# A change to a kernel

A Trainium2 kernel in raw Bass. Each change is traced through the code before it is run; then its result is given, and at the end why.

## The inputs

From the reference program:

~~~python
D_MODEL = 1024
BATCH = 1
SEQ = 512
DEPTH = 1
N_MIXERS = 2
POOL_EXPAND = 2
D_POOL = POOL_EXPAND * D_MODEL
POOL_WINDOWS = (2, 4, 8, 16)
N_POOL_GROUPS = len(POOL_WINDOWS)
POOL_GROUP = D_POOL // N_POOL_GROUPS
HEAD_DIM = 64
N_HEADS = D_MODEL // HEAD_DIM
N_KV = 4
HPG = N_HEADS // N_KV
D_ATT = N_HEADS * HEAD_DIM
D_KV = N_KV * HEAD_DIM
N_BRANCH = 3
CMP_BLOCK = 32
CMP_STRIDE = 16
CMP_HIDDEN = 4 * HEAD_DIM
SEL_BLOCK = 64
SEL_TOPN = 8
WINDOW = 256
Q_BLOCK = 64
NSA_SPLITS = (D_ATT, D_KV, D_KV, D_KV, D_KV, D_KV, D_KV, D_ATT, N_BRANCH * N_HEADS)
NSA_VALUE_SLOTS = (2, 4, 6)
D_NSA_IN = sum(NSA_SPLITS)
N_POOL_LAYERS = (DEPTH + N_MIXERS - 1) // N_MIXERS
N_NSA_LAYERS = DEPTH // N_MIXERS
DN_ALPHA = (2.0 * DEPTH) ** 0.25
DN_BETA = (8.0 * DEPTH) ** -0.25
LN_EPS = 1e-5
NEG_INF = -1e30
FORCE_SCORE = 1e9
CHUNK = 64
MIX_WIDTH = D_MODEL
CONV_W = MIX_WIDTH // 2
LRU_W = MIX_WIDTH - CONV_W
N_CONV_HEADS = 8
N_LRU_HEADS = 8
CONV_HD = CONV_W // N_CONV_HEADS
def setup_inputs(seed=0):
    out = dict(first_inputs(seed))
    for name, value in second_inputs(seed + 1).items():
        if name != "x":
            out[name + "_2"] = value
    return out
def setup_inputs(seed=0):
    import zlib
    import numpy as np
    out = dict(_drawn_inputs(seed))
    spreads = {}
    factors = {'pool_scale': 8.0,
     'norm1_g_2': 5.534,
     'conv_b_b_2': 3.409,
     'b_r_2': 21.672,
     'b_i_2': 8.0,
     'gn_a_2': 52.439,
     'gn_b_2': 59.463,
     'norm2_g_2': 25.721,
     'final_g_2': 25.55}
    for name, (base, spread) in spreads.items():
        noise = np.random.default_rng([zlib.crc32(name.encode()), seed]).standard_normal(out[name].shape)
        drawn = base * np.exp(spread * noise) if base else spread * noise
        out[name] = __import__('jax').numpy.asarray(drawn.astype(out[name].dtype))
    for name, factor in factors.items():
        out[name] = (out[name] * factor).astype(out[name].dtype)
    return out
~~~

## The kernel

This version passes the check below. Parts that the changes do not touch are left out, as marked.

~~~python
import concourse.bass as bass
from concourse import mybir
from contextlib import ExitStack
P = 128
T = 512
NT = T // P
DM = 1024
KD = DM // P
WINDOWS = (2, 4, 8, 16)
NG = len(WINDOWS)
GC = 4
PAD = 16
# ... lines 13 to 17 left out
NPAIR = 12
ADA_RING = 2
ADA_ACC = 3
WSLOTS = 4
NIN = NG * 8
NWO = 16
NRES = 6
NSEQ = NIN + NWO - NRES
FIRST2 = NIN + NWO
NJ = 4
XR, GR, GCT, XA, GB = range(5)
HEADS = 8
TOPK = 16
NKEYS = 128
DKH = 64
# ... lines 33 to 39 stand in the diff
LOWEST = -3.0e38
C_C, C_SCALE = 0, 8
C_CONVA, C_CONVB = 24, 36
C_CBB, C_BR, C_BI, C_LAM, C_GNA, C_GNB, NPAR = 52, 56, 60, 64, 68, 72, 76
def mixers_and_peer(nc, x, xT, par, ln_g, ln_b, w_in, w_grp, w_out, w_ada, b_ada, norm1, w_in2,
                    w_r, w_i, w_out2, norm2, w_q, keysT, experts, final_g, out):
    f32, u32, f32r = mybir.dt.float32, mybir.dt.uint32, mybir.dt.float32r
    ALU, ACT, AX = mybir.AluOpType, mybir.ActivationFunctionType, mybir.AxisListType
    with ExitStack() as ctx:
        def sb(name, shape, dt=f32):
            return ctx.enter_context(nc.sbuf_tensor(name, shape, dt))
        def sem(name):
            return ctx.enter_context(nc.semaphore(name))
        XRES = (nc.sbuf_base + 31) // 32 * 32
        xres = sb("xres", [P, NT, DM])
        ada = sb("ada", [P, 6, DM])
        LNW = (nc.sbuf_base + 31) // 32 * 32
        lnw = sb("lnw", [P, 2, DM])
        ident = sb("ident", [P, P])
# ... lines 59 to 63 left out
        stats = sb("stats", [P, 17])
        lnst = sb("lnst", [P, NT, 12])
# ... lines 66 to 77 left out
        w_hl = parts("w_hl", 32, WSLOTS - 1, DM)
        w_hl_lnw = nc.alloc_sbuf_tensor_at("w_hl_lnw", [P, 2, DM], f32r, offset=LNW)
        w_hl_top = nc.alloc_sbuf_tensor_at("w_hl_top", [P, 2, DM], f32r, offset=ARENA + 148 * 1024)
# ... lines 81 to 92 left out
        ntmp = view(118.375, DM)
# ... lines 94 to 97 left out
        wres_hl = parts("wres_hl", 76, 4, DM)
        wres2_hl = parts("wres2_hl", 60, NRES - 4, DM)
        h1tmp = view(108, 2 * DM).rearrange("p (a f) -> p a f", a=2)
        junk1 = view(118.375, DM)
        h1T_hl = parts("h1T_hl", 0, KD, T)
        wout2 = view(60, KD * DM).rearrange("p (k f) -> p k f", k=KD)
# ... lines 104 to 108 left out
        xtmp = view(128, DM)
        junk2 = view(151, DM)
        wq = view(0, KD * DM).rearrange("p (k f) -> p k f", k=KD)
        ring = view(32, RING * 2 * DM).rearrange("p (r f) -> p r f", r=RING)
        outb = view(96, DM)
        diag = view(100, RING * P).rearrange("p (r f) -> p r f", r=RING)
        h2 = view(108, (NT + 1) * DM).rearrange("p (t f) -> p t f", t=NT + 1)
        cur = view(132, 2 * NKEYS).rearrange("p (c n) -> p c n", c=2)
        cand = view(133, TOPK * TOPK).rearrange("p (a b) -> p a b", a=TOPK)
        hot = view(134, TOPK * 2 * TOPK).rearrange("p (k c a) -> p k c a", k=TOPK, c=2)
        rest = view(136, 2 * NKEYS)
        gate, dots, acts = (view(137 + 0.125 * i, 2 * TOPK).rearrange("p (e n) -> p e n", e=2) for i in range(3))
        idxf = view(137.5, TOPK)
        keys = view(144, HEADS * NKEYS).rearrange("p (h n) -> p h n", h=HEADS)
        h2T = lnw[:, 0, :].rearrange("p (k f) -> p k f", k=KD)
        qT = ada[:, 0, 0:2 * P].rearrange("p (a t) -> p a t", a=2)
        h2next = ada[:, 1, :]
        h2cur = ada[:, 2, :]
        fing = ada[:, 3, :]
# ... lines 128 to 135 left out
        def raw_of(n):
            if NSEQ <= n < FIRST2:
                i = n - NSEQ
                return view((76 + 8 * i if i < 4 else 60 + 8 * (i - 4)) + 4, DM)
            r = n % WSLOTS
            if r < WSLOTS - 1:
                return view(32 + 8 * r + 4, DM)
            return lnw[:, 1, :] if n < NSEQ else view(152, DM)
# ... lines 144 to 151 left out
        def ada_bank(p):
            if p >= PAIR0[NG]:
                return ps[6 + p - PAIR0[NG]]
            g = max(g for g in range(NG) if PAIR0[g] <= p)
            return ps[4 + p - PAIR0[g]]
        topv = sb("topv", [P, 2, TOPK])
        topi = sb("topi", [P, 2, TOPK], u32)
        topf = sb("topf", [P, 2, TOPK])
        best = sb("best", [P, TOPK])
        bpos = sb("bpos", [P, TOPK], u32)
        ab = sb("ab", [P, TOPK, 2], u32)
        abf = sb("abf", [P, TOPK, 2])
        iota16 = sb("iota16", [P, TOPK])
        top1 = sb("top1", [P, 1])
        esum = sb("esum", [P, 1])
        idx = sb("idx", [P, 2, TOPK], u32)
        ps = [ctx.enter_context(nc.psum_tensor(f"ps{i}", [P, T], f32)) for i in range(8)]
# ... lines 169 to 180 left out
        bd_in, keys_in, wout2_in, wq_in, fing_in = map(sem, ("bd_in", "keys_in", "wout2_in", "wq_in", "fing_in"))
# ... lines 182 to 202 left out
        cx_ready, yb_ready, ya_ready, yT_ready = map(sem, ("cx_ready", "yb_ready", "ya_ready", "yT_ready"))
        v_ready = sem("v_ready")
        tanh_ready = sem("tanh_ready")
        om_ready, om_root = sem("om_ready"), sem("om_root")
        var_ready, row_ready, root_ready = sem("var_ready"), sem("row_ready"), sem("root_ready")
        rn_ready = sem("rn_ready")
        h2n_ready = sem("h2n_ready")
        y2_mm, y2_read, h2_ready, h2_tr, h2T_ready = map(
            sem, ("y2_mm", "y2_read", "h2_ready", "h2_tr", "h2T_ready"))
        q_mm, q_copied, score_mm, score_ready = map(sem, ("q_mm", "q_copied", "score_mm", "score_ready"))
        arr = [sem(f"arr{r}") for r in range(RING)]
        slot_free = sem("slot_free")
        pool_go = sem("pool_go")
        vec_go = sem("vec_go")
        best_ready, exp_ready, idx_ready = map(sem, ("best_ready", "exp_ready", "idx_ready"))
# ... lines 218 to 223 stand in the diff
        @block.sync
        def _(sp):
            def load_chunk(n):
                if n < NSEQ:
                    if n >= WSLOTS:
                        sp.wait_ge(w_mm, n - WSLOTS + 1)
                elif n >= FIRST2 + WSLOTS:
                    sp.wait_ge(w_mm, mm_count(n - WSLOTS))
                if n < NIN:
                    src = w_in[n // 8, n % 8, :, :]
                elif n < FIRST2:
                    src = w_out[n - NIN, :, :]
                else:
                    src = w_in2[(n - FIRST2) // 5, (n - FIRST2) % 5, :, :]
# ... lines 238 to 250 left out
            for t in range(NT):
# ... lines 252 to 263 left out
            sp.wait_ge(yout_mm, NT)
            load_chunk(FIRST2 + WSLOTS - 1)
            sp.wait_ge(bd_zero, 2)
            for e in range(2):
                r = slice(64 * e, 64 * e + 64)
                sp.dma_start(bdr[r, :, r], w_r[e, :, :, :]).then_inc(bd_in, 16)
                sp.dma_start(bdi[r, :, r], w_i[e, :, :, :]).then_inc(bd_in, 16)
            sp.dma_start(keys.rearrange("p h n -> p (h n)"), keysT).then_inc(keys_in, 16)
            for n in range(FIRST2 + WSLOTS, FIRST2 + 5 * NJ):
                load_chunk(n)
                if n == FIRST2 + 6:
                    sp.wait_ge(h1_tr, NT)
# ... lines 276 to 278 left out
            sp.wait_ge(h2_ready, NT)
            sp.dma_start(fing, row_on_all(final_g)).then_inc(fing_in, 16)
            with sp.Fori(0, NT, 1) as t:
                for half in range(2):
                    sp.wait_ge(out_ready, 2 * t + half + 1)
                    c = slice(half * T, (half + 1) * T)
                    sp.dma_start(out[bass.ds(t * P, P), c], outb[:, c]).then_inc(out_stored, 16)
                sp.wait_ge(out_stored, 32 * t + 32)
                sp.sem_inc(outb_free, 1)
        @block.gpsimd
        def _(pool):
            nc.gpsimd.memset(ident[:, :], 0.0).then_inc(consts, 1)
            nc.gpsimd.memset(ones[:, :], 1.0).then_inc(consts, 1)
            nc.gpsimd.iota(iota16[:, :], pattern=[[1, TOPK]], base=0, channel_multiplier=0,
# ... lines 293 to 296 left out
            nc.gpsimd.affine_select(out=ident[:, :], in_=ident[:, :], compare_op=ALU.not_equal, fill=1.0,
# ... lines 298 to 311 left out
            for n in range(6):
                pool.dma_start(ada[:, n, :], row_on_all(b_ada[n * DM:(n + 1) * DM])).then_inc(bada_in, 16)
# ... lines 314 to 322 left out
            pool.wait_ge(yout_mm, NT)
# ... lines 324 to 326 left out
            with pool.Fori(0, STEPS // 2, 1) as i:
                for e in range(2):
                    pool.wait_ge(idx_ready, 2 * i + e + 1)
                    pool.sem_inc(pool_go, 1)
                    for n in range(TOPK):
                        pool.wait_ge(slot_free, 2 * TOPK * i + TOPK * e + n + 1)
                        pool.sem_inc(pool_go, 1)
                        nc.gpsimd.indirect_dma_start(
                            ring[:, n % RING, :], None, experts,
                            bass.IndirectOffsetOnAxis(ap=idx[:, e, n:n + 1], axis=0)).then_inc(arr[n % RING], 16)
        @block.tensor
        def _(pe):
            mm = nc.tensor.matmul
# ... lines 340 to 343 left out
            def chunk_mm(dst, w, x_hl, tok=slice(0, T), x_ready=None):
                for k in range(KD):
# ... lines 346 to 348 left out
                    last = split_mm(dst[:, tok], (w[:, 0, c], w[:, 1, c]), (x_hl[:, k, 0, tok], x_hl[:, k, 1, tok]),
                                    k == 0, k == KD - 1)
                if tok.stop == T:
                    last.then_inc(w_mm, 1)
# ... lines 353 to 358 left out
            for g in range(NG):
# ... lines 360 to 368 left out
                for d in range(GC):
                    for c in range(GC):
# ... lines 371 to 373 left out
                        last = split_mm(ps[d][:, :], (wgrp_hi[:, c, f], wgrp_lo[:, c, f]),
                                        (pooled_hi[:, c, :], pooled_lo[:, c, :]), c == 0, c == GC - 1)
                    last.then_inc(grp_mm, 1)
# ... lines 377 to 379 left out
            def wout_mm(c, t, first, final):
                bank = ps[4 * (c // 8) + t]
                w = hl_of(NIN + c)
                for i in range(2):
                    k, f = 2 * (c % 8) + i, slice(i * T, (i + 1) * T)
                    tok = slice(t * P, (t + 1) * P)
                    last = split_mm(bank[:, :], (yin_hi[:, k, tok], yin_lo[:, k, tok]), (w[:, 0, f], w[:, 1, f]),
                                    first and i == 0, final and i == 1)
                return last
            for c in range(NWO - NRES):
# ... lines 390 to 397 left out
                for t in range(NT):
                    if c == 0:
                        pe.wait_ge(yin_ready, NKP - NT + t + 1)
                    last = wout_mm(c, t, c % 8 == 0, c == 7)
                last.then_inc(w_mm, 1)
            for t in range(NT):
                for c in range(NWO - NRES, NWO):
                    if t == 0:
                        pe.wait_ge(lo_ready, NIN + c + 1)
                    last = wout_mm(c, t, False, c == NWO - 1)
                last.then_inc(yout_mm, 1)
            def transpose_h1(t):
                pe.wait_ge(h1_ready, t + 1)
                for k in range(KD):
                    bank = ps[t] if k < 4 else ps[4 + t]
                    last = nc.tensor.transpose(bank[:, (k % 4) * P:(k % 4 + 1) * P],
                                               h1tmp[:, t % 2, k * P:(k + 1) * P], ident[:, :])
                last.then_inc(h1_tr, 1)
            for t in range(NT - 1):
# ... lines 417 to 419 left out
            for s in (XR, GR):
                pe.wait_ge(lo_ready, first + s + 1)
                chunk_mm(ps[s], hl_of(first + s), h1T_hl, slice(0, T // 2))
            transpose_h1(NT - 1)
            def head_means(n):
# ... lines 425 to 427 left out
                mm(ps[7][:, :], lhsT=headmean[:, :], rhs=(sqb if n % 2 == 0 else sqa)[:, 0:T],
                   start=True, stop=True).then_inc(norm_mm, 1)
            pe.wait_ge(h1_lo, 2 * NT)
            read_by = {XR: xr_copied, GR: gg_ready, GCT: gc_copied, XA: v_ready, GB: ya_ready}
            for j in range(NJ):
                for s in range(5):
# ... lines 434 to 437 left out
                    chunk_mm(ps[s], hl_of(n), h1T_hl, slice(T // 2 if n < first + 2 else 0, T))
# ... lines 439 to 442 left out
                    if s == GR:
# ... lines 444 to 447 left out
                        mm(ps[5][:, :], lhsT=bdr[:, j, :], rhs=cx[:, 0:T], start=True, stop=True).then_inc(gates_mm, 1)
                        mm(ps[6][:, :], lhsT=bdi[:, j, :], rhs=cx[:, 0:T], start=True, stop=True).then_inc(gates_mm, 1)
            def wout2_mm(t, half, early):
                for n, k in enumerate(k for k in range(KD) if (k % NJ < NJ - 1) == early):
                    last = mm(ps[2 * t + half][:, :], lhsT=yT[:, k, t * P:(t + 1) * P],
                              rhs=wout2[:, k, half * T:(half + 1) * T], start=early and n == 0,
                              stop=not early and n == 1)
                if not early:
                    last.then_inc(y2_mm, 1)
# ... lines 457 to 471 left out
            def transpose_h2(src, bank):
                for k in range(KD):
                    last = nc.tensor.transpose(ps[bank + k // 4][:, (k % 4) * P:(k % 4 + 1) * P],
                                               src[:, k * P:(k + 1) * P], ident[:, :])
                last.then_inc(h2_tr, 1)
            def query(h, bank):
                for k in range(KD):
                    last = mm(ps[bank][:, 0:P], lhsT=wq[:, k, (h % HEADS) * P:(h % HEADS + 1) * P],
                              rhs=h2T[:, k, :], start=(k == 0), stop=(k == KD - 1))
                last.then_inc(q_mm, 1)
            def score(h, bank):
                for c in range(2):
                    r = slice(DKH * c, DKH * c + DKH)
                    last = mm(ps[bank + c][:, 0:NKEYS], lhsT=qT[r, h % 2, :], rhs=keys[r, h % HEADS, :],
                              start=True, stop=True)
                last.then_inc(score_mm, 1)
            pe.wait_ge(h2_ready, 1)
            transpose_h2(h2[:, 0, :], 0)
# ... lines 490 to 495 left out
            score(0, 6)
            pe.sem_inc(slot_free, EARLY)
# ... lines 498 to 500 left out
            score(1, 2)
# ... lines 502 to 504 left out
            pe.wait_ge(score_ready, 2)
            for half in range(2):
                for early in (True, False):
                    wout2_mm(3, half, early)
            pe.wait_ge(y2_mm, 2 * NT)
            pe.sem_inc(slot_free, RING - EARLY)
            pe.wait_ge(y2_read, NT)
            pe.sem_inc(tile_read, 2)
            pe.wait_ge(vconsts, 2)
            with pe.Fori(0, NT, 1) as t:
                pe.wait_ge(tile_read, 2 * t + 2)
                for e in range(HEADS):
                    h = e + 2
                    for n in range(TOPK):
                        pe.wait_ge(diag_ready, t * (HEADS * TOPK) + TOPK * e + n + 1)
                        for half in range(2):
                            last = mm(ps[half][:, :], lhsT=diag[:, n % RING, :],
                                      rhs=ring[:, n % RING, DM + half * T:DM + (half + 1) * T],
                                      start=(e == 0 and n == 0), stop=(e == HEADS - 1 and n == TOPK - 1))
                            if e == HEADS - 1 and n == TOPK - 1 and half == 0:
                                last.then_inc(tile_mm, 1)
                        last.then_inc(slot_free, 1)
                        if n == 1:
# ... lines 528 to 538 stand in the diff
        def _(act):
            def hi_part(n):
                act.wait_ge(*raw_arrival(n))
                nc.scalar.copy(hl_of(n)[:, 0, :], raw_of(n)).then_inc(hi_ready, 1)
            hi_part(0)
            for k in range(KD):
                act.wait_ge(xT_in[k // 2], 16)
                nc.scalar.copy(xT_hl[:, k, 0, :], xT_s[:, k, :]).then_inc(x_hi, 1)
            hi_part(1)
            act.wait_ge(par_in, 16)
            nc.scalar.activation(cact[:, :], pars[:, C_C:C_C + KD], ACT.Silu).then_inc(cact_ready, 1)
            act.wait_ge(vconsts, 1)
            def grp_hi_parts(g, *chunks):
                for c in chunks:
                    act.wait_ge(grp_arr, 16 * g + 16)
                    if g:
                        act.wait_ge(grp_mm, GC * g)
                    nc.scalar.copy(wgrp_hi[:, c, :], wgrp[:, c, :]).then_inc(grp_hi, 1)
                    act.wait_ge(m_ready, GC * g + c + 1)
                    nc.scalar.copy(pooled_hi[:, c, :], pooled[:, c, :]).then_inc(grp_hi, 1)
            for g in range(NG):
                for s in range(GC):
# ... lines 561 to 564 left out
                    nc.scalar.copy(upad[:, s, PAD:], ps[s][:, :]).then_inc(u_ready, 1)
                    if g == 0 and s == 1:
                        act.wait_ge(lam_one, 1)
                        nc.scalar.activation(lscr[:, 0, :], lscr[:, 0, :], ACT.Exp, scale=-1.0).then_inc(lam_exp, 1)
# ... lines 569 to 571 left out
                for s in range(GC):
# ... lines 573 to 580 left out
                    nc.scalar.activation(zs[:, s, :], ps[GC + s][:, :], ACT.Silu).then_inc(z_ready, 1)
            def yin_hi_part(c):
                act.wait_ge(yin_ready, c + 1)
                nc.scalar.copy(yin_hi[:, c, :], yin[:, c, :]).then_inc(yin_hi_ready, 1)
# ... lines 585 to 591 left out
            def root_of_squares(row, junk, nth):
                act.wait_ge(row_ready, nth)
                nc.scalar.activation(junk, row, ACT.Square, accum_out=stats[:, 14:15])
                act.drain()
                nc.scalar.activation(stats[:, 14:15], stats[:, 14:15], ACT.Sqrt, scale=1.0 / DM,
                                     bias=stats[:, 15:16]).then_inc(root_ready, 1)
            def h1_hi_part(t):
                act.wait_ge(h1_tr, t + 1)
                for b in range(2):
                    k, tok = slice(4 * b, 4 * b + 4), slice(t * P, (t + 1) * P)
                    nc.scalar.copy(h1T_hl[:, k, 0, tok],
                                   ps[4 * b + t][:, :].rearrange("p (k f) -> p k f", k=4)).then_inc(h1_hi, 1)
            for t in range(NT):
                if t == NT - 1:
# ... lines 606 to 608 left out
                nc.scalar.activation(stats[:, 13:14], stats[:, 13:14], ACT.Sqrt,
                                     bias=stats[:, 16:17]).then_inc(root_ready, 1)
                root_of_squares(xres[:, t, :], junk1, t + 1)
            for t in range(NT - 2, NT):
# ... lines 613 to 615 left out
            def head_root(n):
# ... lines 617 to 619 left out
                nc.scalar.activation(rn[:, 0:T], ps[7][:, :], ACT.Sqrt, bias=stats[:, 15:16]).then_inc(rn_ready, 1)
# ... lines 621 to 623 left out
            for j in range(NJ):
                act.wait_ge(w_mm, NSEQ + 5 * j + XR + 1)
                nc.scalar.copy(xrp[:, 3:3 + T], ps[XR][:, :]).then_inc(xr_copied, 1)
# ... lines 627 to 633 left out
                nc.scalar.activation(gg[:, 0:T], ps[GR][:, :], ACT.Gelu).then_inc(gg_ready, 1)
                if j:
                    head_root(2 * j - 1)
                for n, (dst, bias) in enumerate(((rt, C_BR), (iu, C_BI))):
                    act.wait_ge(gates_mm, 2 * j + n + 1)
                    nc.scalar.activation(dst[:, 0:T], ps[5 + n][:, :], ACT.Sigmoid,
                                         bias=pars[:, bias + j:bias + j + 1]).then_inc(sig_ready, 1)
                act.drain()
                nc.scalar.activation(rt[:, 0:T], rt[:, 0:T], ACT.Tanh,
                                     scale=lrate[:, j:j + 1]).then_inc(tanh_ready, 1)
                act.wait_ge(w_mm, NSEQ + 5 * j + GCT + 1)
                nc.scalar.copy(gcs[:, 0:T], ps[GCT][:, :]).then_inc(gc_copied, 1)
# ... lines 646 to 660 left out
            def copy_h2T(nth, bank):
                act.wait_ge(h2_tr, nth)
                for b in range(2):
                    nc.scalar.copy(h2T[:, 4 * b:4 * b + 4, :],
                                   ps[bank + b][:, :].rearrange("p (k f) -> p k f", k=4)).then_inc(h2T_ready, 1)
            def copy_q(h, bank, nth):
                act.wait_ge(q_mm, nth)
                nc.scalar.copy(qT[:, h % 2, :], ps[bank][:, 0:P]).then_inc(q_copied, 1)
            def copy_score(bank, nth):
                act.wait_ge(score_mm, nth)
                for c in range(2):
                    nc.scalar.copy(cur[:, c, :], ps[bank + c][:, 0:NKEYS]).then_inc(score_ready, 1)
            root_of_squares(xres[:, 0, :], junk2, NT + 1)
            copy_h2T(1, 0)
            root_of_squares(xres[:, 1, :], junk2, NT + 2)
            copy_q(0, 0, 1)
            copy_score(6, 1)
            copy_q(1, 1, 2)
            act.wait_ge(best_ready, 1)
            nc.scalar.activation(best[:, :], best[:, :], ACT.Exp, accum_out=esum[:, :]).then_inc(exp_ready, 1)
            act.wait_ge(idx_ready, 1)
            copy_score(2, 2)
# ... lines 683 to 709 stand in the diff
            for b in (upad[:, :, 0:PAD], wa[:, 0:PAD], wb[:, 0:PAD]):
                nc.vector.memset(b, 0.0)
            nc.vector.memset(stats[:, 15:16], EPS)
            nc.vector.memset(stats[:, 16:17], LN_EPS)
            nc.vector.memset(headmean[:, :], 0.0)
            dve.drain()
            for e in range(2):
                r = slice(64 * e, 64 * e + 64)
                nc.vector.memset(headmean[r, r], 1.0 / 64)
            dve.drain()
            dve.sem_inc(vconsts, 1)
            def lo_part(n):
                dve.wait_ge(hi_ready, n + 1)
                tt(hl_of(n)[:, 1, :], raw_of(n), hl_of(n)[:, 0, :].bitcast(f32), ALU.subtract).then_inc(lo_ready, 1)
            lo_part(0)
            for k in range(KD):
                dve.wait_ge(x_hi, k + 1)
                tt(xT_hl[:, k, 1, :], xT_s[:, k, :], xT_hl[:, k, 0, :].bitcast(f32), ALU.subtract).then_inc(x_lo, 1)
            lo_part(1)
            dve.wait_ge(consts, 5)
            nc.vector.reciprocal(invcnt[:, :], invcnt[:, :])
# ... lines 731 to 733 left out
            ts(lscr[:, 1, :], lam, -1.0, None, ALU.mult)
            dve.drain()
            tt(lscr[:, 0, :], lam, lscr[:, 1, :], ALU.max).then_inc(lam_one, 1)
            dve.drain()
            ts(lscr[:, 1, :], lscr[:, 1, :], 0.0, None, ALU.max)
            def lam_tail(part):
                if part == 0:
                    dve.wait_ge(lam_exp, 1)
                    ts(lscr[:, 0, :], lscr[:, 0, :], 1.0, None, ALU.add).then_inc(lam_one, 1)
                if part == 1:
                    dve.wait_ge(lam_ln, 1)
                    tt(lrate[:, :], lscr[:, 0, :], lscr[:, 1, :], ALU.add)
                    dve.drain()
                    ts(lrate[:, :], lrate[:, :], -4.0, None, ALU.mult).then_inc(lrate_ready, 1)
            def ada_half(b):
# ... lines 749 to 752 left out
                for k in range(ADA_K):
                    w, ck = adaring[:, b % ADA_RING, k, :], cact[:, ADA_K * (b % 2) + k:ADA_K * (b % 2) + k + 1]
                    if b % 2 == 0 and k == 0:
                        last = ts(dst, w, ck, None, ALU.mult)
                    else:
                        dve.drain()
                        last = stt(dst, w, ck, dst, ALU.mult, ALU.add)
                last.then_inc(ada_acc, 1)
            def ada_add(p):
                dve.wait_ge(acc_mm, p + 1)
                q, c = p // 2, slice(p % 2 * ADA_W, (p % 2 + 1) * ADA_W)
                dst = ada[:, q, c]
                dve.wait_ge(bada_in, 96)
                last = tt(dst, ada_bank(p)[:, :], dst, ALU.add)
                if q in (1, 4):
                    dve.wait_ge(ntmp_in, 16 if q == 1 else 32)
                    dve.drain()
                    last = stt(dst, dst, 1.0, ntmp[:, c], ALU.add, ALU.mult)
                last.then_inc(ada_added, 1)
            def window(g, s):
# ... lines 773 to 776 left out
                for i in range(g + 1):
                    dst = wa if i % 2 == 0 else wb
                    tt(dst[:, PAD:], src[:, PAD:], src[:, PAD - shift:PAD + T - shift], ALU.add)
# ... lines 780 to 784 left out
                stt(pooled[:, s, :], src[:, PAD:], 1.0 / w, upad[:, s, PAD:], ALU.mult, ALU.subtract)
                tt(other[:, PAD:PAD + w - 1], src[:, PAD:PAD + w - 1], invcnt[:, 0:w - 1], ALU.mult)
                dve.drain()
                tt(pooled[:, s, 0:w - 1], other[:, PAD:PAD + w - 1], upad[:, s, PAD:PAD + w - 1],
                   ALU.subtract).then_inc(m_ready, 1)
            def yin_lo_part(c):
                dve.wait_ge(yin_hi_ready, c + 1)
                tt(yin_lo[:, c, :], yin[:, c, :], yin_hi[:, c, :].bitcast(f32), ALU.subtract).then_inc(yin_lo_ready, 1)
            def split_grp(g, c):
                for n, (dst, src, hi) in enumerate(((wgrp_lo, wgrp, wgrp_hi), (pooled_lo, pooled, pooled_hi))):
                    dve.wait_ge(grp_hi, 2 * GC * g + 2 * c + n + 1)
                    last = tt(dst[:, c, :], src[:, c, :], hi[:, c, :].bitcast(f32), ALU.subtract)
                last.then_inc(grp_lo, 1)
            def gated(g, d):
# ... lines 799 to 801 left out
                stt(yin[:, c, :], ps[d][:, :], pars[:, C_SCALE + c:C_SCALE + c + 1], zs[:, d, :],
                    ALU.mult, ALU.mult).then_inc(yin_ready, 1)
# ... lines 804 to 848 left out
            def first_half(t):
                row = xres[:, t, 0:T]
# ... lines 851 to 853 left out
            dve.wait_ge(x_in, 16 * NT)
# ... lines 855 to 861 left out
            def inverse_root(col, nth):
                dve.wait_ge(root_ready, nth)
                nc.vector.reciprocal(stats[:, col:col + 1], stats[:, col:col + 1])
                dve.drain()
            def h1_lo_part(t):
                for b in range(2):
                    dve.wait_ge(h1_hi, 2 * t + b + 1)
                    k, tok = slice(4 * b, 4 * b + 4), slice(t * P, (t + 1) * P)
                    tt(h1T_hl[:, k, 1, tok], ps[4 * b + t][:, :].rearrange("p (k f) -> p k f", k=4),
                       h1T_hl[:, k, 0, tok].bitcast(f32), ALU.subtract).then_inc(h1_lo, 1)
            dve.wait_ge(ln_in, 32)
            for t in range(NT):
                dve.wait_ge(yout_mm, t + 1)
                row, h1 = xres[:, t, :], h1tmp[:, t % 2, :]
                stt(row[:, T:], row[:, T:], ALPHA, ps[4 + t][:, :], ALU.mult, ALU.add)
                dve.drain()
                nc.vector.bn_stats(lnst[:, t, 6:12], row[:, T:])
                dve.drain()
                nc.vector.bn_aggr(stats[:, 12:14],
                                  lnst[:, t, :].rearrange("p (a b) -> p a b", a=2)).then_inc(var_ready, 1)
                dve.drain()
                if t == NT - 1:
                    h1_lo_part(0)
                stt(row, row, stats[:, 12:13], lnw[:, 0, :], ALU.subtract, ALU.mult)
                inverse_root(13, 2 * t + 1)
                stt(row, row, stats[:, 13:14], lnw[:, 1, :], ALU.mult, ALU.add).then_inc(row_ready, 1)
# ... lines 888 to 890 left out
                tt(h1, row, ada[:, 1, :], ALU.mult)
                if t == NT - 1:
                    h1_lo_part(1)
                inverse_root(14, 2 * t + 2)
                stt(h1, h1, stats[:, 14:15], ada[:, 0, :], ALU.mult, ALU.add).then_inc(h1_ready, 1)
            for t in range(NT - 2, NT):
# ... lines 897 to 900 left out
            dve.sem_inc(pads2, 1)
            def par(col, j):
                return pars[:, col + j:col + j + 1]
            def head_norm(n):
# ... lines 905 to 907 left out
                nc.vector.reciprocal(rn[:, 0:T], rn[:, 0:T])
                dve.drain()
                stt(yT[:, k, :], y[:, 0:T], par(gn, j), rn[:, 0:T], ALU.mult, ALU.mult).then_inc(yT_ready, 1)
# ... lines 911 to 913 left out
            for j in range(NJ):
# ... lines 915 to 919 left out
                ts(c, xrp[:, 0:T], pars[:, w:w + 1], par(C_CBB, j), ALU.mult, ALU.add)
                for k in range(1, 4):
                    dve.drain()
                    last = stt(c, xrp[:, k:k + T], pars[:, w + k:w + k + 1], c, ALU.mult, ALU.add)
                last.then_inc(cx_ready, 1)
# ... lines 925 to 932 left out
                ts(d, th, -1.0, 1.0, ALU.mult, ALU.add)
                tt(u, u, c, ALU.mult)
                dve.drain()
                nc.vector.reciprocal(d, d)
                dve.drain()
                stt(a, th, 1.0, d, ALU.add, ALU.mult)
                stt(o, th, -2.0, d, ALU.mult, ALU.mult)
                dve.drain()
                stt(o, a, 1.0, o, ALU.add, ALU.mult)
                dve.drain()
                ts(o, o, 0.0, None, ALU.max).then_inc(om_ready, 1)
# ... lines 944 to 946 left out
                tt(vp[:, 2:2 + T], gcs[:, 0:T], ps[XA][:, :], ALU.mult).then_inc(v_ready, 1)
# ... lines 948 to 950 left out
                ts(ca, vp[:, 0:T], pars[:, w:w + 1], None, ALU.mult)
                for k in range(1, 3):
                    dve.drain()
                    stt(ca, vp[:, k:k + T], pars[:, w + k:w + k + 1], ca, ALU.mult, ALU.add)
                next_lo(5 * j + 6)
                dve.wait_ge(om_root, j + 1)
                tt(u, u, o, ALU.mult)
                dve.drain()
                nc.vector.tensor_tensor_scan(h, a, u, 0.0, ALU.mult, ALU.add)
                dve.drain()
                dve.wait_ge(gg_ready, j + 1)
                tt(y, y, h, ALU.mult).then_inc(yb_ready, 1)
                dve.wait_ge(w_mm, NSEQ + 5 * j + GB + 1)
                tt(ca, ca, ps[GB][:, :], ALU.mult).then_inc(ya_ready, 1)
            head_norm(2 * NJ - 2)
            head_norm(2 * NJ - 1)
            def make_h2(t):
                dve.wait_ge(y2_mm, 2 * t + 2)
                row, hrow = xres[:, t, :], h2[:, t, :]
                dve.drain()
                for half in range(2):
                    c = slice(half * T, (half + 1) * T)
                    last = tt(xtmp[:, c], ps[2 * t + half][:, :], ada[:, 2, c], ALU.mult)
                last.then_inc(y2_read, 1)
                dve.drain()
                tt(row, row, xtmp, ALU.add).then_inc(row_ready, 1)
                dve.drain()
                tt(hrow, row, ada[:, 4, :], ALU.mult)
                inverse_root(14, 2 * NT + t + 1)
                stt(hrow, hrow, stats[:, 14:15], ada[:, 3, :], ALU.mult, ALU.add).then_inc(h2_ready, 1)
# ... lines 981 to 1091 stand in the diff
    import concourse.bacc as bacc
    from concourse.bass_utils import run_bass_kernel_spmd
    a = {k: np.asarray(v) for k, v in inputs.items()}
    def channels(v):
        v = v.reshape(-1, v.shape[-1] // P, P)
        return v.transpose(2, 1, 0).reshape(P, -1)
    def k_major(w):
        return w.reshape(-1, P, w.shape[-1]).transpose(1, 0, 2).reshape(P, -1)
    w_in = a["pool_w_in"][0].reshape(KD, P, 2, NG, GC, P)
    w_in = w_in.transpose(3, 2, 4, 1, 0, 5).reshape(NG, 2 * GC, P, DM)
    w_in2 = a["w_in_2"][0].reshape(KD, P, 5, NJ, P)
    w_in2 = w_in2[:, :, [3, 4, 1, 2, 0]].transpose(3, 2, 1, 0, 4).reshape(NJ, 5, P, DM)
    w_ada = a["w_ada_2"][0].reshape(2, ADA_K, P, NPAIR, ADA_W).transpose(3, 0, 2, 1, 4).reshape(2 * NPAIR, P, ADA_K * ADA_W)
    arrays = {
        "x": a["x"][0],
# ... lines 1107 to 1115 left out
        "w_out": a["pool_w_out"][0].reshape(8, 2, P, 2, T).transpose(3, 0, 2, 1, 4).reshape(NWO, P, DM),
# ... lines 1117 to 1123 left out
        "keysT": a["sub_keys_2"][0].transpose(1, 3, 0, 2).reshape(P, HEADS * NKEYS),
# ... lines 1125 to 1133 left out
    args.append(nc.dram_tensor("out_x", (T, DM), mybir.dt.float32, kind="ExternalOutput").ap())
# ... lines 1135 to 1137 left out
~~~

## The check

Each version is built for the chip and then run in the instruction-level simulator with its race detector on. The run must end, and the outputs must be finite and agree with the reference within bounds. A version can fail by a data race, a semaphore race, a deadlock, NaN or inf, wrong values, a read of memory that it has not written, or a refusal by the build. The simulator fills memory that was never written with NaN and refuses most reads of bytes that still belong to an earlier tile. The race detector takes semaphore waits and drains, with what follows from them, as order. Queue order serves between TensorE's matmuls and transposes, except in the row-tile case below; on another engine it does not order a compute instruction's write after an earlier compute instruction's read, whatever the distance. It also counts as data races, when nothing orders them, two engines on one PSUM bank and 32-partition quadrant, reads included; two matmuls from different row tiles of one tiling mode into one bank and quadrant; and two Pool instructions in which different Q7 cores both read or both write the same 16 partitions, the cores being counted from each operand's start partition. A wait on an engine's compute instruction covers its earlier compute instructions. Most reads of SBUF or PSUM bytes last written under another tensor's name are refused, padding included.

## Change 1, to the kernel above

~~~diff
--- before.py
+++ after.py
@@ -33,7 +33,7 @@
 RING = 8
 EARLY = 3
 STEPS = NT * HEADS
-BATCH = 2
+SLOTS = HEADS * TOPK
 LN_EPS = 1e-5
 EPS = 1e-6
 ALPHA = 2.0 ** 0.25
@@ -218,6 +218,8 @@
         dots_done, gelu_done, diag_ready = map(sem, ("dots_done", "gelu_done", "diag_ready"))
         tile_mm, tile_read = sem("tile_mm"), sem("tile_read")
         out_ready, out_stored, outb_free = sem("out_ready"), sem("out_stored"), sem("outb_free")
+        def score_out(h, c):
+            return ps[6 + c][:, h % 2 * NKEYS:(h % 2 + 1) * NKEYS]
         block = ctx.enter_context(nc.Block())
         def row_on_all(row):
             return row.rearrange("(a n) -> a n", a=1).to_broadcast([P, DM])
@@ -528,11 +530,15 @@
                             if h == HEADS:
                                 pe.wait_ge(h2T_ready, 2 * t + 4)
                             query(h, 2 + h % 2)
-                        if n == 5:
+                        if n == 4:
                             pe.wait_ge(q_copied, HEADS * t + h + 1)
                             pe.wait_ge(score_ready, 2 * HEADS * t + 2 * (h - 1))
-                            score(h, 4 + 2 * (h % 2))
-                        if n == 7 and h == HEADS - 1:
+                            for c in range(2):
+                                r = slice(DKH * c, DKH * c + DKH)
+                                last = mm(score_out(h, c), lhsT=qT[r, h % 2, :], rhs=keys[r, h % HEADS, :],
+                                          start=True, stop=True)
+                            last.then_inc(score_mm, 1)
+                        if n == 5 and h == HEADS - 1:
                             pe.wait_ge(h2n_ready, t + 1)
                             transpose_h2(h2next, 2)
         @block.scalar
@@ -683,27 +689,35 @@
             root_of_squares(xres[:, 2, :], junk2, NT + 3)
             root_of_squares(xres[:, 3, :], junk2, NT + 4)
             act.wait_ge(vconsts, 2)
-            with act.Fori(0, NT, 1) as t:
-                for e in range(HEADS):
-                    step, h = t * HEADS + e, e + 2
-                    for b in range(TOPK // BATCH):
-                        act.wait_ge(dots_done, step * TOPK + BATCH * (b + 1))
-                        nc.scalar.activation(acts[:, e % 2, BATCH * b:BATCH * (b + 1)],
-                                             dots[:, e % 2, BATCH * b:BATCH * (b + 1)], ACT.Gelu).then_inc(gelu_done, 1)
-                        if b == 1:
-                            copy_q(h, 2 + h % 2, HEADS * t + h + 1)
-                        if b == 2 and h == HEADS - 2:
-                            act.wait_ge(h2_tr, t + 1)
-                            nc.scalar.copy(h2next, h2[:, t + 1, :]).then_inc(h2n_ready, 1)
-                        if b == 3:
-                            act.wait_ge(best_ready, step + 2)
-                            nc.scalar.activation(best[:, :], best[:, :], ACT.Exp,
-                                                 accum_out=esum[:, :]).then_inc(exp_ready, 1)
-                            act.wait_ge(idx_ready, step + 2)
-                            copy_score(4 + 2 * (h % 2), HEADS * t + h + 1)
-                        if b == 5 and h == HEADS - 1:
-                            copy_h2T(t + 2, 2)
-                root_of_squares(outb, junk2, 2 * NT + 1 + t)
+            def act_step(step, parity, switch=None, row=None):
+                for n in range(TOPK):
+                    act.wait_ge(dots_done, step * TOPK + n + 1)
+                    nc.scalar.activation(acts[:, parity, n:n + 1], dots[:, parity, n:n + 1], ACT.Gelu).then_inc(gelu_done, 1)
+                    if n == 3:
+                        copy_q(parity, 2 + parity, step + 3)
+                        act.wait_ge(best_ready, step + 2)
+                        nc.scalar.activation(best[:, :], best[:, :], ACT.Exp, accum_out=esum[:, :]).then_inc(exp_ready, 1)
+                    if n == 6:
+                        act.wait_ge(score_mm, step + 3)
+                        for c in range(2):
+                            nc.scalar.copy(cur[:, c, :], score_out(parity, c)).then_inc(score_ready, 1)
+                    if n == 2 and row is not None:
+                        root_of_squares(outb, junk2, row)
+                    if n == 9 and switch is not None:
+                        copy_h2T(switch + 2, 2)
+            act_step(0, 0)
+            act_step(1, 1)
+            with act.Fori(0, NT - 1, 1) as t:
+                act.wait_ge(h2_tr, t + 1)
+                nc.scalar.copy(h2next, h2[:, t + 1, :]).then_inc(h2n_ready, 1)
+                for e in range(2, HEADS + 2):
+                    act_step(t * HEADS + e, e % 2, t if e == HEADS - 3 else None,
+                             t + 2 * NT + 1 if e == HEADS + 1 else None)
+            act.wait_ge(h2_tr, NT)
+            nc.scalar.copy(h2next, h2[:, NT, :]).then_inc(h2n_ready, 1)
+            for e in range(2, HEADS):
+                act_step((NT - 1) * HEADS + e, e % 2, NT - 1 if e == HEADS - 3 else None)
+            root_of_squares(outb, junk2, 3 * NT)
         @block.vector
         def _(dve):
             tt, ts, stt = nc.vector.tensor_tensor, nc.vector.tensor_scalar, nc.vector.scalar_tensor_tensor
@@ -981,111 +995,146 @@
             make_h2(0)
             make_h2(1)
             cf = cand.rearrange("p a b -> p (a b)")
-            def choose(part, to):
-                dve.drain()
-                if part < 2:
-                    c = part
+            def key_piece(c, piece):
+                dve.drain()
+                if piece == 0:
                     nc.vector.max(topv[:, c, 0:8], cur[:, c, :])
                     dve.drain()
                     nc.vector.max_index(topi[:, c, 0:8], topv[:, c, 0:8], cur[:, c, :])
+                if piece == 1:
                     nc.vector.match_replace(rest[:, 0:NKEYS], topv[:, c, 0:8], cur[:, c, :], LOWEST)
                     dve.drain()
                     nc.vector.max(topv[:, c, 8:16], rest[:, 0:NKEYS])
-                    dve.drain()
+                if piece == 2:
                     nc.vector.max_index(topi[:, c, 8:16], topv[:, c, 8:16], rest[:, 0:NKEYS])
                     dve.drain()
                     ts(topf[:, c, :], topi[:, c, :], float(NKEYS) if c == 0 else 1.0, None, ALU.mult)
-                if part == 2:
+            def pair_piece(piece):
+                dve.drain()
+                if piece == 0:
                     tt(cand, topv[:, 0, :].unsqueeze(2).to_broadcast([P, TOPK, TOPK]),
                        topv[:, 1:2, :].to_broadcast([P, TOPK, TOPK]), ALU.add)
                     dve.drain()
                     nc.vector.max(best[:, 0:8], cf)
+                if piece == 1:
+                    nc.vector.max_index(bpos[:, 0:8], best[:, 0:8], cf)
+                if piece == 2:
+                    nc.vector.match_replace(rest, best[:, 0:8], cf, LOWEST)
                     dve.drain()
-                    nc.vector.max_index(bpos[:, 0:8], best[:, 0:8], cf)
-                    nc.vector.match_replace(rest, best[:, 0:8], cf, LOWEST)
-                if part == 3:
                     nc.vector.max(best[:, 8:16], rest)
-                    dve.drain()
+                if piece == 3:
                     nc.vector.max_index(bpos[:, 8:16], best[:, 8:16], rest)
                     nc.vector.tensor_copy(top1[:, :], best[:, 0:1])
-                    dve.drain()
+                if piece == 4:
+                    ts(best[:, :], best[:, :], top1[:, 0:1], None, ALU.subtract).then_inc(best_ready, 1)
                     ts(ab[:, :, 0], bpos[:, :], 4, None, ALU.logical_shift_right)
                     ts(ab[:, :, 1], bpos[:, :], TOPK - 1, None, ALU.bitwise_and)
-                    ts(best[:, :], best[:, :], top1[:, 0:1], None, ALU.subtract).then_inc(best_ready, 1)
                     dve.drain()
                     nc.vector.tensor_copy(abf[:, :, :], ab[:, :, :])
-                if part == 4:
+            def index_piece(piece, to):
+                dve.drain()
+                if piece == 0:
                     tt(hot, abf[:, :, :].unsqueeze(3).to_broadcast([P, TOPK, 2, TOPK]),
                        iota16[:, :].unsqueeze(1).unsqueeze(1).to_broadcast([P, TOPK, 2, TOPK]), ALU.is_equal)
-                    dve.drain()
+                if piece == 1:
                     tt(hot, hot, topf[:, :, :].unsqueeze(1).to_broadcast([P, TOPK, 2, TOPK]), ALU.mult)
-                    dve.drain()
+                if piece == 2:
                     nc.vector.tensor_reduce(idxf, hot.rearrange("p k c a -> p k (c a)"), AX.X, ALU.add)
-                    dve.drain()
+                if piece == 3:
                     nc.vector.tensor_copy(idx[:, to, :], idxf).then_inc(idx_ready, 1)
-                if part == 5:
-                    nc.vector.reciprocal(esum[:, :], esum[:, :])
-                    dve.drain()
-                    ts(gate[:, to, :], best[:, :], esum[:, 0:1], None, ALU.mult)
-                    dve.drain()
+            def gate_piece(to):
+                nc.vector.reciprocal(esum[:, :], esum[:, :])
+                dve.drain()
+                ts(gate[:, to, :], best[:, :], esum[:, 0:1], None, ALU.mult)
+                dve.drain()
             dve.wait_ge(score_ready, 2)
-            for part in range(5):
-                choose(part, 0)
+            for c in range(2):
+                for piece in range(3):
+                    key_piece(c, piece)
+            for piece in range(5):
+                pair_piece(piece)
+            for piece in range(4):
+                index_piece(piece, 0)
             dve.wait_ge(exp_ready, 1)
-            choose(5, 0)
+            gate_piece(0)
             make_h2(2)
             dve.wait_ge(score_ready, 4)
-            choose(0, 1)
-            choose(1, 1)
+            for c in range(2):
+                for piece in range(3):
+                    key_piece(c, piece)
             make_h2(3)
             nc.vector.memset(h2[:, NT, :], 0.0)
+            pair_piece(0)
+            pair_piece(1)
             dve.drain()
             dve.sem_inc(vconsts, 1)
             dve.sem_inc(outb_free, 1)
             nc.vector.tensor_copy(h2cur, h2[:, 0, :])
             dve.drain()
-            beside = {0: 2, 1: 3, 2: 4, 4: 5, 5: 0, 6: 1}
-            with dve.Fori(0, NT, 1) as t:
-                with dve.Fori(0, HEADS // 2, 1) as i:
-                    for e in range(2):
-                        step = t * HEADS + i * 2 + e
-                        for b in range(TOPK // BATCH):
-                            for n in range(BATCH * b, BATCH * (b + 1)):
-                                dve.wait_ge(arr[n % RING], step * (16 * TOPK // RING) + 16 * (n // RING + 1))
-                                urow = ring[:, n % RING, 0:DM]
-                                nc.vector.tensor_tensor_reduce(
-                                    out=urow, in0=urow, in1=h2cur, scale=1.0, scalar=0.0, op0=ALU.mult,
-                                    op1=ALU.add, accum_out=dots[:, e, n:n + 1]).then_inc(dots_done, 1)
-                            if b in beside:
-                                part = beside[b]
-                                if part == 0:
-                                    dve.wait_ge(score_ready, 2 * step + 6)
-                                    dve.sem_inc(vec_go, 1)
-                                if part == 5:
-                                    dve.wait_ge(exp_ready, step + 2)
-                                    dve.sem_inc(vec_go, 1)
-                                choose(part, 1 - e)
-                            dve.wait_ge(gelu_done, step * (TOPK // BATCH) + b + 1)
-                            for n in range(BATCH * b, BATCH * (b + 1)):
-                                ts(diag[:, n % RING, :], ident[:, :], acts[:, e, n:n + 1], gate[:, e, n:n + 1],
-                                   ALU.mult, ALU.mult).then_inc(diag_ready, 1)
-                dve.wait_ge(fing_in, 16)
-                dve.wait_ge(outb_free, t + 1)
-                for half in range(2):
-                    if half == 0:
+            def output(t, piece):
+                c = slice(piece % 2 * T, (piece % 2 + 1) * T)
+                if piece < 2:
+                    if piece == 0:
+                        dve.wait_ge(outb_free, t + 1)
+                        dve.sem_inc(vec_go, 1)
                         dve.wait_ge(tile_mm, t + 1)
                     else:
-                        dve.wait_ge(slot_free, (t + 1) * (HEADS * TOPK) + RING)
-                    c = slice(half * T, (half + 1) * T)
-                    tt(outb[:, c], ps[half][:, :], ada[:, 5, c], ALU.mult).then_inc(tile_read, 1)
+                        dve.wait_ge(slot_free, (t + 1) * SLOTS + RING)
+                    tt(outb[:, c], ps[piece][:, :], ada[:, 5, c], ALU.mult).then_inc(tile_read, 1)
+                elif piece < 4:
                     dve.drain()
                     last = tt(outb[:, c], outb[:, c], xres[:, t, c], ALU.add)
-                last.then_inc(row_ready, 1)
+                    if piece == 3:
+                        last.then_inc(row_ready, 1)
+                else:
+                    if piece == 4:
+                        dve.wait_ge(fing_in, 16)
+                        inverse_root(14, t + 3 * NT + 1)
+                    stt(outb[:, c], outb[:, c], stats[:, 14:15], fing[:, c], ALU.mult, ALU.mult).then_inc(out_ready, 1)
+            beside = {(0, 1): (0, 1), (0, 7): (2,), (0, 15): (3,), (1, 7): (4,), (1, 15): (5,)}
+            def two_steps(s0, done=None):
+                for e in range(2):
+                    step = s0 + e
+                    for n in range(TOPK):
+                        dve.wait_ge(arr[n % RING], step * (16 * TOPK // RING) + 16 * (n // RING + 1))
+                        urow = ring[:, n % RING, 0:DM]
+                        nc.vector.tensor_tensor_reduce(
+                            out=urow, in0=urow, in1=h2cur, scale=1.0, scalar=0.0, op0=ALU.mult,
+                            op1=ALU.add, accum_out=dots[:, e, n:n + 1]).then_inc(dots_done, 1)
+                        if n < 3:
+                            pair_piece(n + 2)
+                        elif n < 7:
+                            index_piece(n - 3, 1 - e)
+                        elif n == 7:
+                            dve.wait_ge(exp_ready, step + 2)
+                            dve.sem_inc(vec_go, 1)
+                            gate_piece(1 - e)
+                        else:
+                            if n == 8:
+                                dve.wait_ge(score_ready, 2 * step + 6)
+                                dve.sem_inc(vec_go, 1)
+                            if n < 14:
+                                key_piece((n - 8) // 3, (n - 8) % 3)
+                            else:
+                                pair_piece(n - 14)
+                        dve.wait_ge(gelu_done, step * TOPK + n + 1)
+                        ts(diag[:, n % RING, :], ident[:, :], acts[:, e, n:n + 1], gate[:, e, n:n + 1],
+                           ALU.mult, ALU.mult).then_inc(diag_ready, 1)
+                        if done is not None:
+                            for piece in beside.get((e, n), ()):
+                                output(done, piece)
+            two_steps(0)
+            with dve.Fori(0, NT - 1, 1) as t:
+                with dve.Fori(0, HEADS // 2 - 1, 1) as i:
+                    two_steps(t * HEADS + i * 2 + 2)
+                dve.drain()
                 nc.vector.tensor_copy(h2cur, h2[:, t + 1, :])
-                inverse_root(14, 3 * NT + 1 + t)
-                for half in range(2):
-                    c = slice(half * T, (half + 1) * T)
-                    stt(outb[:, c], outb[:, c], stats[:, 14:15], fing[:, c], ALU.mult, ALU.mult).then_inc(out_ready, 1)
+                dve.drain()
+                two_steps(t * HEADS + HEADS, done=t)
+            with dve.Fori(0, HEADS // 2 - 1, 1) as i:
+                two_steps(i * 2 + (NT - 1) * HEADS + 2)
+            for piece in range(6):
+                output(NT - 1, piece)
 _OUT = (1, T, DM)
 def kernel(**inputs):
     import numpy as np
~~~

### Trace

1. Hunks, in order.
- Constants: `BATCH` goes, `SLOTS = 128` arrives.
- `score_out(h, c)`: bank `ps[6 + c]`, columns 0..127 or 128..255 by `h % 2`.
- PE loop: score moves from n=5, banks 4..7, to n=4, banks 6 and 7. `transpose_h2(h2next, 2)` moves from n=7 to n=5.
- ACT: one Gelu per slot. `copy_q` and Exp at n=3, score copy at n=6, `copy_h2T` at n=9, the output row's squares at n=2 of a later step. The `h2next` copy moves to before step 8t+2.
- DVE: `choose` is split into pieces spread over n. The output of tile t is interleaved into steps 8t+8 and 8t+9. Loops are peeled.

2. Do the steps cover 0..31 exactly once? DVE: `two_steps(0)` gives 0,1. For t=0..2 the inner i=0..2 gives 8t+2..8t+7, and `two_steps(t * HEADS + HEADS, done=t)` gives 8t+8, 8t+9. At t=2 that ends at 25. The tail gives 26..31. ACT: 0,1, then 8t+2..8t+9 for t=0..2, then 26..31. `s0` is always even, so DVE's `e` equals ACT's `parity`. They agree.

3. PE score against ACT's copy in one bank. At step s, PE's head s+2 writes `ps[6]` and `ps[7]` at n=4. The previous head s+1 sat in the other columns of the same banks. `score_ready >= 16t + 2(h-1)` covers only head h-2, since head h raises the count to 2h+2. Can ACT still be reading head h-1? ACT copies it at step s-1, n=6. PE at n=4 has passed `diag_ready` for (s,4). DVE issued that after `gelu_done >= 16s+5`, and this Gelu follows the copy on ACT. A wait on an engine's compute instruction covers its earlier compute instructions, so the read is ordered. At s=0, head 1 was in banks 2 and 3, and its copy precedes `score_ready` 4, then `vconsts` 2. `make_h2(3)` reads `ps[6]` and `ps[7]`, and PE waits `y2_read` NT before the loop.

4. Row tiles: c=0 uses rows 0..63 into `ps[6]`, and c=1 uses rows 64..127 into `ps[7]`. No bank receives both in this loop. `start=True` clears written bits over the bank, not data, as the Trainium skill's PSUM page says, and each score is a single matmul. No partial sum is lost.

5. Banks 2 and 3. Query h writes 2+h%2 at n=1. Head h-2's copy is covered by the n=4 wait of the preceding step (`q_copied` counts h+1 per head). The transpose at e=5 (h=7), n=5 follows `q_copied >= 8t+8`, so heads 6 and 7 are both copied. ACT's `copy_h2T(t+2, 2)` at step 8t+5, n=9 waits `h2_tr` t+2. Query 8 waits `h2T_ready` 2t+4, which is 2 from the prologue plus 2 per tile. Closed.

6. `h2next`: ACT waits `h2_tr >= t+1` (1 at t=0, from the initial transpose), copies `h2[:, t+1, :]`, and raises `h2n_ready` to t+1. PE needs that at step 8t+5. The last copy reads `h2[:, NT, :]`, set by memset before `vconsts` 2. It is written memory.

7. Counts on ACT at step s. `q_mm` s+3 is head s+2, issued at PE n=1. `best_ready` s+2: the prologue gives 1 and `pair_piece(4)` at n=2 gives s+2. `score_mm` s+3 is PE's n=4. `exp_ready` s+2 is awaited by DVE at n=7 and raised at ACT n=3. `score_ready` 2s+6 is awaited at DVE n=8 and raised at ACT n=6. At s=31 these need heads 32 and 33, and PE at e=7 issues h=9 of t=3, which is head 33. Each producer's slot number is below its consumer's.

8. Data flow of the pieces. Keys of head s+2 are done at n=8..13, pairs 0 and 1 at n=14,15, pairs 2..4 at n=0..2 of s+1, the index at n=3..6, the gate at n=7. `cf` lives from n=14 to n=0 and nothing else writes it. `rest` is used by pairs at n=0,1 and by keys at n>=9. `topf` is written at n=10,13 and read at n=4 of the next step. `best` is rewritten at n=14, after the gate read at n=7. The prologue does keys, pair 0 and pair 1 of head 1 before step 0, after `gate_piece(0)` used `best`. It matches the rotation.

9. Drains on DVE. Every key, pair and index piece begins with `dve.drain()`. Inside key 0, `max` and `max_index` are separated by one, as are `match_replace` and `max` in key 1 and pair 2. Pair 3 reads `best` and `rest` drained. Pair 4 rewrites `best` after its drain, and `abf` follows another. `gate_piece` has no opening drain: `reciprocal` touches `esum`, whose last writer is ACT under `exp_ready`. The write of `gate[:, 1-e]` comes after its inner drain, and the last reads of that half were in step s-1. Closed.

10. Cross-engine overwrites. `cur`: ACT writes at (s,6), and DVE last read it at (s-1,12); ACT's `dots_done` 16s+7 covers that. `idx[:, 1-e]` is rewritten at (s,6), and its gathers, step s-1, have all landed because DVE waited every `arr` of that step. `acts` and `esum` are covered by `dots_done`. `dots[:, e, n]` is covered by the earlier `gelu_done`. `diag` and ring slots: `arr` follows Pool's `slot_free` wait on PE. `qT` parity: head s's `score_mm` was awaited at ACT step s-2.

11. Tile boundary, t=0. PE's tile 1 waits `tile_read` 4. DVE supplies it with output pieces 0 and 1 at (step 8, n=1). Can DVE get there? `slot_free` stands at 128+8 after tile 0, so gathers for slots 0..7 of step 8 may run. `idx_ready` 9 came at step 7, n=6. ACT's Gelus n=0,1 of step 8 have no PE wait before them, and its step 7 waits are met by PE inside tile 0. `tile_mm` 1 needs only diags already issued. Piece 1's `slot_free >= 136` is exactly the tile's end count, and PE cannot pass its own gate before both reads. Banks 0 and 1 are safe and no cycle forms.

12. Output row. Piece 3 at (8,15) raises `row_ready` to 9, from 4 + 4 + 1. ACT waits t+9 at step 9, n=2, after the Gelu. The `root_ready` target t+13 equals 8 + 4 + t + 1, awaited by DVE at (9,7). ACT meets it without needing DVE beyond (9,2). The last ACT call uses row 12, which is 9+3. Pieces 2 and 3 open with drains, and piece 4 drains in `inverse_root`. Piece 5 at (9,15) raises `out_ready` to 2. Tile 1's piece 0 waits `outb_free` 2, from SP after `out_stored` 32. Closed.

13. `h2cur` is copied between two drains after step 8t+7, before step 8t+8, with `h2[:, t+1, :]`. Output uses `xres[:, t, c]`, the finished tile. Right rows both times.

14. Operands: the ACT Gelu on `[P,1]` SBUF slices and the score copy from PSUM are legal. No memory is added. Uses of `BATCH` in left-out lines cannot be seen; every printed use is replaced.

15. Weighing: no fault was found. The riskiest new access is PE's score write into `ps[6]` and `ps[7]`, beside ACT's read of the preceding head in the same bank. It closes through `dve.wait_ge(gelu_done, step * TOPK + n + 1)` and `diag_ready`. The next risk is the tile boundary, closed by the eight free ring slots. The forecast is a pass.

Verdict before the run: it passes the check (chance of passing: 87 in 100).

### Result

The version passed the check. It also gave the right result on a Trainium2 chip.

## Why change 1 passed

A near version deadlocked:

~~~text
DeadlockException: Deadlock detected!
simulate(): machine quiescent with 15 timeline(s) still parked — deadlock:
  Core 0: DVE waits for ACT, ACT waits for DVE.
  The program has branches, so an instruction said to be still to come may never run.
  Core 0: DVE is stuck at I-7227 (Reciprocal, kernel.py:876): root_ready (Sem179) is 12 and must be >= 13. ACT I-4872 (Activation, kernel.py:602) would add 1, but comes 19 instructions after I-4838, where ACT is stuck; 1 more instruction would add to it.
[cut]
~~~

From that version to this one:

~~~diff
--- before.py
+++ after.py
@@ -690,5 +690,5 @@
             root_of_squares(xres[:, 3, :], junk2, NT + 4)
             act.wait_ge(vconsts, 2)
-            def act_step(step, parity, switch=None):
+            def act_step(step, parity, switch=None, row=None):
                 for n in range(TOPK):
                     act.wait_ge(dots_done, step * TOPK + n + 1)
@@ -702,4 +702,6 @@
                         for c in range(2):
                             nc.scalar.copy(cur[:, c, :], score_out(parity, c)).then_inc(score_ready, 1)
+                    if n == 2 and row is not None:
+                        root_of_squares(outb, junk2, row)
                     if n == 9 and switch is not None:
                         copy_h2T(switch + 2, 2)
@@ -710,6 +712,6 @@
                 nc.scalar.copy(h2next, h2[:, t + 1, :]).then_inc(h2n_ready, 1)
                 for e in range(2, HEADS + 2):
-                    act_step(t * HEADS + e, e % 2, t if e == HEADS - 3 else None)
-                root_of_squares(outb, junk2, t + 2 * NT + 1)
+                    act_step(t * HEADS + e, e % 2, t if e == HEADS - 3 else None,
+                             t + 2 * NT + 1 if e == HEADS + 1 else None)
             act.wait_ge(h2_tr, NT)
             nc.scalar.copy(h2next, h2[:, NT, :]).then_inc(h2n_ready, 1)
~~~

The weakest place is the final normalisation of an output tile, which is now spread over the next tile's slots. For t=0, DVE's piece 3 at step 8, slot 15 raises `row_ready` to 9. At step 9, slot 7, piece 4 runs `inverse_root(14, t + 3 * NT + 1)`, so it needs `root_ready` 13. DVE issues the slot 8 dot only after that.

ACT must therefore produce the squares and root without any dot past slot 7 of step 9. `if n == 2 and row is not None` does this: it needs `dots_done` 147 and `row_ready` 9, both reached before DVE's wait.

The near version called `root_of_squares(outb, junk2, t + 2 * NT + 1)` after all the steps, behind every Gelu of step 9. The message shows DVE at the Reciprocal with `root_ready` 12, needing 13. The ACT instruction that would add 1 stands 19 instructions after the one where ACT is stuck. ACT is likely at the slot 8 Gelu, waiting for `dots_done` 153, which DVE issues only after the Reciprocal.

The deciding rule comes from the code: each engine's stream runs in order, so a value must be produced before its producer waits on something the consumer issues later. The message confirms the cycle.

The trace in hindsight. The forecast was right. Step 12 decided it: it recounts `row_ready` 9 and `root_ready` 13, and says ACT supplies the root "without needing DVE beyond (9,2)". That is exactly what the near version lacked. Step 15 ranks the score banks and the tile boundary as the main risks and leaves this wait unranked, although step 12 had closed it.

The bank ordering in step 3, the counts in step 7 and the `slot_free` count of 136 in step 11 recount correctly. The pass settles for this run the doubts about the banks, the boundary and the piece rotation. Step 14 leaves uses of `BATCH` in omitted lines open, and the successful build settles that.

To carry over. When an epilogue is interleaved into a later loop, find the slot at which the consumer blocks, and check that the other engine's producer stands before any wait on what the consumer issues after that slot. Recount both semaphores for the first tile.
